# A change to a kernel

A Trainium2 kernel in raw Bass. Each change is traced through the code before it is run; then its result is given, and at the end why.

## The inputs

From the reference program:

~~~python
D_MODEL = 1024
BATCH = 1
SEQ = 256
DEPTH = 2
DEC_BATCH = 8
DEC_SEQ = 4
PAST_LEN = 1024
PAGE_SIZE = 128
N_EVEN = (DEPTH + 1) // 2
N_ODD = DEPTH // 2
D_FF = 2816
EPS = 1e-6
H_A = 8
DH_A = 64
H_IDX = 16
D_IDX = 64
TOPK_MAX = 256
IDX_Q_BLOCK = 64
H_B = 8
DH_B = 64
R_DECAY = 64
R_AAA = 64
R_GATE = 128
D_B_IN = 3 * H_B * DH_B + R_DECAY + R_AAA + R_GATE
LNX_EPS = 64e-5
H_C = 4
DK_C = 64
DV_C = 128
ROPE_BASE = 10000.0
H_D = 4
DK_D = 64
DV_D = 128
CONV_W = 4
CHUNK = 64
D_AB_IN = 3 * H_A * DH_A + H_IDX * D_IDX + D_IDX + H_IDX + D_B_IN
D_AB_OUT = H_A * DH_A + H_B * DH_B
D_CD_IN = 2 * H_C * DK_C + 2 * H_C * DV_C + 2 * H_D * DK_D + 2 * H_D * DV_D + 2 * H_D
D_CD_OUT = H_C * DV_C + H_D * DV_D
kernel_name = 'hybrid_dsa_rwkv7_retnet_mlstm_step'
F32 = jnp.float32
~~~

The reference program's inputs, by name, type and shape:

~~~text
x_prompt: float32 [1, 256, 1024]
x_sample: float32 [8, 4, 1024]
cache_k: float32 [1, 80, 128, 8, 64]
cache_v: float32 [1, 80, 128, 8, 64]
cache_kidx: float32 [1, 80, 128, 64]
state_rwkv: float32 [1, 8, 8, 64, 64]
state_shift: float32 [1, 8, 1792]
state_ret: float32 [1, 8, 4, 64, 128]
state_mlstm_C: float32 [1, 8, 4, 128, 64]
state_mlstm_n: float32 [1, 8, 4, 64]
state_mlstm_m: float32 [1, 8, 4]
state_conv: float32 [1, 8, 3, 512]
page_table: int32 [8, 8]
norm_g: float32 [2, 6, 1024]
ffn_wg: float32 [2, 2, 1024, 2816]
ffn_wu: float32 [2, 2, 1024, 2816]
ffn_wd: float32 [2, 2, 2816, 1024]
ab_w_in: float32 [1, 1024, 4432]
ab_w_out: float32 [1, 1024, 1024]
kidx_g: float32 [1, 64]
rwkv_mu: float32 [1, 1792]
rwkv_w0: float32 [1, 512]
rwkv_w2: float32 [1, 64, 512]
rwkv_a0: float32 [1, 512]
rwkv_a2: float32 [1, 64, 512]
rwkv_g2: float32 [1, 128, 512]
rwkv_kk: float32 [1, 512]
rwkv_ka: float32 [1, 512]
rwkv_rk: float32 [1, 8, 64]
rwkv_lnx_g: float32 [1, 512]
rwkv_lnx_b: float32 [1, 512]
cd_w_in: float32 [1, 1024, 3080]
cd_w_out: float32 [1, 1024, 1024]
ret_gn: float32 [1, 4, 128]
conv_w: float32 [1, 4, 512]
conv_b: float32 [1, 512]
mlstm_if_b: float32 [1, 2, 4]
mlstm_gn: float32 [1, 4, 128]
~~~

## The kernel

This version passes the check below. Parts that the changes do not touch are left out, as marked.

~~~python
from collections import namedtuple
from contextlib import ExitStack
import numpy as np
import concourse.bass as bass
from concourse import mybir
F32 = mybir.dt.float32
I32 = mybir.dt.int32
ALU = mybir.AluOpType
ACT = mybir.ActivationFunctionType
AX_X = mybir.AxisListType.X
P = 128
D_MODEL, D_FF = 1024, 2816
# ... lines 13 to 17 left out
NT = TP + NS
# ... lines 19 to 25 left out
class Chip:
    def __init__(self, nc, ctx, ins, outs):
# ... lines 28 to 46 left out
        self.ident = sb("ident", [P, P])
# ... lines 48 to 71 left out
        psum = ctx.enter_context(nc.psum_tensor("psum", [P, 8, BANK], F32))
# ... lines 73 to 134 left out
def act_mask(act, hi, a):
    return act.activation(hi, a, ACT.Copy)
# ... lines 137 to 189 left out
class Pre:
# ... lines 191 to 196 left out
    def act_high(self, act, n):
        c = self.c
        act.activation(c.xhi[:, n], c.x[:, n], ACT.Copy, scale=c.gains[:, self.gain, n:n + 1]).then_inc(c.xhi_made, 1)
# ... lines 200 to 232 left out
class Tail:
# ... lines 234 to 250 left out
    def pe_between(self, pe, w, a):
# ... lines 252 to 256 left out
        for q in range(4):
            mm = pe.matmul(c.banks[1][:, q * QT:q * QT + QT], c.ident[:, 32 * q:32 * q + 1].to_broadcast([P, P]), self.rpost[:, :], start=True, stop=True)
# ... lines 259 to 277 left out
    def dve(self, dve):
# ... lines 279 to 286 left out
        def scaled(n0, n1):
            r = c.banks[1][:, 0:NT].rearrange("p (a t) -> p a t", a=1).to_broadcast([P, n1 - n0, NT])
# ... lines 289 to 337 left out
def start_stage(c, gain, prefetch):
# ... lines 339 to 349 left out
    def scalar(act):
        for t, n in ((c.ones, "ones"), (c.eps, "eps"), (c.ident, "ident"), (c.half_ones, "half_ones")):
# ... lines 352 to 372 left out
def ffn_stage(c, f, pre, next_gain, prefetch):
# ... lines 374 to 444 left out
    def scalar(act):
# ... lines 446 to 451 left out
        for n in range(KT):
# ... lines 453 to 456 left out
            act.activation(yg[:, n], c.banks[4 + n % 2][:, 0:NT], ACT.Copy, scale=c.gains[:, gain, n:n + 1]).then_inc(y_done, 1)
# ... lines 458 to 549 left out
def project_dve(c, dve, z, z_done, npairs, splits, first, pre):
    def take(u, i=0):
        dve.wait_ge(c.pair_done, i * RING + (first + u + 1))
        dve.tensor_tensor(z[:, bass.ds(i * (2 * RING) + 2 * u, 2)] if not first_round(i) else z[:, 2 * u:2 * u + 2],
                          c.two_banks[bank_pair(u, i)][:, :, 0:NT],
                          c.rstd[:, :].rearrange("p (a t) -> p a t", a=1).to_broadcast([P, 2, NT]),
# ... lines 556 to 574 left out
def project_values(c, pe, pair, tile_done, tiles=(0, 1, 2), ks=range(KT)):
    pe.wait_ge(c.pair_split, pair + 2)
    for i in tiles:
        t0, n = TOK[i]
        for k in ks:
            cols = slice(t0, t0 + n)
# ... lines 581 to 585 left out
TOK = ((0, P), (P, P), (TP, NS))
def token_rstd_pe(c, pe, rt_sum):
    for i, (t0, n) in enumerate(TOK):
        mm = pe.matmul(c.banks[7][0:n, i:i + 1], c.rstd[0:1, t0:t0 + n], c.ones[0:1, 0:1], start=True, stop=True)
# ... lines 590 to 600 left out
def recurrence(c, z, ymix, ymix_lo, idx, A, par, zlast, shared, pages, small, out):
    nc = c.nc
    S = {}
# ... lines 604 to 608 left out
        S[n] = c.stage_sem(n + "_rk")
# ... lines 610 to 645 left out
    B = c.banks
# ... lines 647 to 651 left out
    def bc(ap, shape):
        return ap.to_broadcast(shape)
# ... lines 654 to 668 left out
    def restricted_keys(pool):
        pool.wait_ge(S["x_out"], N_POWERS)
        for h in range(HP):
            pool.tensor_tensor(BKb[:, h], BKt[:, 4, h].rearrange("p (a n) -> p a n", a=1).to_broadcast([P, NB, P]),
                               bmask.rearrange("p (b a) -> p b a", a=1).to_broadcast([P, NB, P]), ALU.mult).then_inc(S["ub_done"], 1)
# ... lines 674 to 678 left out
    def mixing(pool):
# ... lines 680 to 689 left out
        def rates(j0, j1, w):
            return mu[:, j0:j1].rearrange("p (j a) -> p j a", a=1).to_broadcast([P, j1 - j0, w])
# ... lines 692 to 775 left out
    def chunks(dve, ln):
# ... lines 777 to 797 left out
        for it in range(1, 6):
            for g, (m0, m1) in enumerate(GROUPS[it > 1]):
# ... lines 800 to 903 left out
    def chunks_out(act):
        for h in range(HP):
            act.wait_ge(S["lora_sum"], 2 * HP + h + 1)
            act.activation(Gt[:, h], free[h][:, 0:NT], ACT.Copy).then_inc(S["lora_out"], 1)
        act.wait_ge(S["zeroed"], 3)
        for c_ in range(CH):
            act.wait_ge(S["act_grp"], c_ + 1)
            n = L if c_ < 4 else NS
            for q in range(2):
                lo = (1 - q) * 64
                last = act.activation(U[lo:lo + n, c_, q], B[1 + c_ % 3][lo:lo + n, 0:256].rearrange("p (h l) -> p h l", h=HP), ACT.Copy)
            last.then_inc(S["act_out"], 1)
        for c_ in range(CH):
            act.wait_ge(S["act_grp"], CH + c_ + 1)
            act.activation(BKt[:, c_], B[1 + (CH + c_) % 3][:, :].rearrange("p (h l) -> p h l", h=HP), ACT.Copy).then_inc(S["act_out"], 1)
        for c_ in range(CH):
            act.wait_ge(S["dve_grp"], 16 + c_)
            act.activation(AKV[:, c_], B[4 + (15 + c_) % 2][:, 0:256].rearrange("p (h n) -> p h n", h=HP), ACT.Copy).then_inc(S["act_out"], 1)
        n = 0
        for it in range(1, 6):
            src, dst = (it - 1) % 2, it % 2
            for g, (m0, m1) in enumerate(GROUPS[it > 1]):
# ... lines 926 to 928 left out
                act.activation(PW[dst][:, m0:m1], B[g][:, 0:w].rearrange("p (m n) -> p m n", n=L), ACT.Copy).then_inc(S["pw_out"], 1)
                if it < 5:
                    act.wait_ge(S["pwt_sum"], n)
                    act.activation(PWT[dst][:, m0:m1], B[3 + g][:, 0:w].rearrange("p (m n) -> p m n", n=L), ACT.Copy).then_inc(S["pwt_out"], 1)
        for h in range(HP):
            act.activation(e3[:, h], Gt[:, h], ACT.Copy, scale=lng[:, h:h + 1]).then_inc(S["lora_out"], 1)
        act.wait_ge(S["i0_sum"], 1)
        act.activation(I0[:, :, :, :], B[5][:, 0:256].rearrange("p (h a t) -> p h a t", h=HP, a=2), ACT.Copy).then_inc(S["i0_out"], 1)
        def solved(c_, n, bank):
            act.wait_ge(S["sa_sum"], n)
            for q in range(2):
                last = act.activation(U[half(q), c_, q], B[bank][half(q), 0:256].rearrange("p (h l) -> p h l", h=HP), ACT.Copy)
            last.then_inc(S["sa_out"], 1)
        def outputs(c_, n, bank):
            act.wait_ge(S["y_sum"], n)
            w = L if c_ < 4 else NS
            act.activation(yT[:, :, c_ * L:c_ * L + w], B[bank][:, 0:HP * w].rearrange("p (h t) -> p h t", h=HP), ACT.Copy).then_inc(S["y_out"], 1)
# ... lines 946 to 991 left out
    def value_products(pe):
# ... lines 993 to 999 left out
        for c_ in range(CH):
# ... lines 1001 to 1003 left out
            for q in range(2):
                lo = (1 - q) * 64
                for h in range(HP):
                    mm = pe.matmul(B[1 + c_ % 3][lo:lo + n, h * L:h * L + L], v[:, h, c_ * L:c_ * L + n],
                                   c.ident[:, half(q)], start=True, stop=True)
            mm.then_inc(S["act_grp"], 1)
    def chunk_products(pe):
        pe.wait_ge(S["bk_done"], 1)
        for c_ in range(CH):
            pe.wait_ge(S["act_out"], CH + c_ - 2)
            for h in range(HP):
                mm = pe.transpose(B[1 + (CH + c_) % 3][:, h * P:h * P + P], BK[:, h, c_].rearrange("p a l -> p (a l)"), c.ident[:, :])
# ... lines 1016 to 1050 left out
        for it in range(1, 6):
# ... lines 1052 to 1057 left out
            for g, (m0, m1) in enumerate(groups):
# ... lines 1059 to 1074 left out
            for g, (m0, m1) in enumerate(groups):
# ... lines 1076 to 1100 left out
        both = [(h, q) for h in range(HP) for q in range(2)]
# ... lines 1102 to 1118 left out
        def inner(c_, bank, n=L):
# ... lines 1120 to 1135 left out
        for h, q in both:
            mm = pe.matmul(B[4][q * 64:q * 64 + NS, h * L:h * L + L], I0[half(q), h, 0], c.ident[half(q), half(q)], start=True, stop=True)
# ... lines 1138 to 1155 left out
        for h, q in both:
            mm = pe.matmul(B[7][half(q), h * NS:h * NS + NS], c.ident[half(q), half(q)], I0[half(q), h, 1], start=False, stop=True, skip_group_check=True)
# ... lines 1158 to 1228 left out
def dsa_stage(c, z, vtok, ymix, ymix_lo, idx, pre, joined):
# ... lines 1230 to 1235 left out
    S = {n: c.stage_sem(n + "_ds") for n in (
        "ki_sq", "ki_sum", "ki_sd", "ki_done", "wi_done", "qi_done", "qz_zero", "qz_done",
        "ip_sum", "ip_rel", "ip_acc", "is_sum", "is_rel", "is_used", "is_out",
        "tp_max", "tp_rep", "mp_done", "q_moved", "ts_max", "ts_rep", "ms_done",
        "sp_sum", "ri_done", "nb_done", "sp_exp", "pn_done", "pt_sum", "pt_out", "op_sum", "op_out",
        "ks_sum", "ks_out", "mb_sum", "mb_done", "ss_nb", "ss_exp", "ss_norm", "st_sum", "st_out", "pv_sum", "pv_out", "kv_used")}
    kv_landed = [c.stage_sem(f"kv_landed{i}") for i in range(6)]
    S["par_loaded"] = idx.par_loaded
    with ExitStack() as ctx:
# ... lines 1245 to 1296 left out
        B = c.banks
# ... lines 1298 to 1368 left out
        def tensor(pe):
# ... lines 1370 to 1387 left out
            for t in range(2):
                pe.matmul(B[1][:, t * 16:t * 16 + 16], z[0:16, 31, t * P:t * P + P], c.ident[0:16, 0:16], start=True, stop=True)
# ... lines 1390 to 1431 left out
            def probs_out(h):
# ... lines 1433 to 1435 left out
                for kt in range(2):
                    for t in range(2):
                        mm = pe.transpose(B[2 + h % 2][:, kt * TP + t * P:kt * TP + t * P + P], pa[:, h % 2, t, kt * P:kt * P + P], c.ident[:, :])
# ... lines 1439 to 1449 left out
            def key_scores(g):
# ... lines 1451 to 1458 left out
                for ch, (c0, w) in enumerate(CHUNKS):
# ... lines 1460 to 1467 left out
            for h in range(8):
# ... lines 1469 to 1475 left out
                for t in range(2):
                    mm = pe.matmul(out[t], c.ident[:, :], mp[:, t], start=False, stop=True, skip_group_check=True)
# ... lines 1478 to 1497 left out
            def weights_transposed(g):
                pe.wait_ge(S["ss_norm"], g + 1)
                for m in range(3):
# ... lines 1501 to 1503 left out
                    for j in range(4 * m, min(4 * m + 4, 9)):
                        w = P if j < 8 else NS
                        mm = pe.transpose(B[m][0:w, (j - 4 * m) * P:(j - 4 * m + 1) * P], sc[:, g, j * P:j * P + w], c.ident[:, :])
                    mm.then_inc(S["st_sum"], 1)
            def heads_transposed(g):
                pe.wait_ge(S["pv_out"], g + 1)
                for h in range(HP):
                    mm = pe.transpose(B[6 * g][:, h * P:h * P + P], pa_flat[:, g, h * P:h * P + P], c.ident[:, :])
# ... lines 1512 to 1546 left out
        def pt_out(act, h):
# ... lines 1548 to 1550 left out
            act.activation(pt[:, h % 2], B[2 + h % 2][:, :].rearrange("p (k n) -> p k n", k=2), ACT.Copy).then_inc(S["pt_out"], 1)
        def scalar(act):
# ... lines 1553 to 1561 left out
            def value_rows(i):
                n = TOK[i][1]
# ... lines 1564 to 1567 left out
                act.activation(vtok[0:n, i], B[4 + i][0:n, :], ACT.Copy, scale=rt[0:n, i:i + 1]).then_inc(v_done, 1)
# ... lines 1569 to 1571 left out
            for i, (t0, n) in enumerate(TOK):
                act.activation(rt[0:n, i:i + 1], B[7][0:n, i:i + 1], ACT.Copy).then_inc(rt_ready, 1)
# ... lines 1574 to 1592 left out
            def keys_out(g):
                for ch, (c0, w) in enumerate(CHUNKS):
                    act.wait_ge(S["ks_sum"], 4 * g + 4)
                    act.activation(sc[:, g, c0:c0 + w], B[5 + ch][:, 0:w], ACT.Copy).then_inc(S["ks_out"], 1)
            def norm(h):
                act.wait_ge(S["ri_done"], h + 1)
                for t in range(2):
                    ins = act.activation(pa[:, h % 2, t], pa[:, h % 2, t], ACT.Copy, scale=ri[:, h % 2, t:t + 1])
# ... lines 1601 to 1620 left out
            def weights_out(g):
                for m in range(3):
                    act.wait_ge(S["st_sum"], 3 * g + m + 1)
                    if m < 2:
                        act.activation(pts[:, g, 4 * m:4 * m + 4], B[m][:, :].rearrange("p (j r) -> p j r", j=4), ACT.Copy).then_inc(S["st_out"], 1)
                    else:
                        act.activation(pts[0:NS, g, 8], B[m][0:NS, 0:P], ACT.Copy).then_inc(S["st_out"], 1)
            def values_out(g):
                act.wait_ge(S["kv_used"], NB + 2 * g + 3)
                act.activation(pa_flat[:, g], B[5 + g][:, :], ACT.Copy).then_inc(S["pv_out"], 1)
# ... lines 1631 to 1637 left out
        def vector(dve):
# ... lines 1639 to 1647 left out
            dve.tensor_tensor(wsel[:, :, :], wmask[:, :, :], B[1][:, 32:64].rearrange("p (a n) -> p a n", a=1).to_broadcast([P, 4, NS]),
# ... lines 1649 to 1740 left out
            def select():
                dve.tensor_scalar(n_equal[:, :], n_above[:, :], -1.0, float(KS), ALU.mult, ALU.add)
                ln(dve.tensor_tensor_scan(rank[:, :], c.ones[0:NS, 0:1].to_broadcast([NS, KEYS]), iss[:, :], 0.0, ALU.mult, ALU.add))
# ... lines 1744 to 1766 left out
            def masked(g):
                for ch, (c0, w) in enumerate(CHUNKS):
# ... lines 1769 to 1826 left out
def cd_stage(c, z, vtok, ymix, ymix_lo, params, pre, out):
# ... lines 1828 to 1834 left out
    S = {n: c.sem(n + "_cm") for n in (
        "n_loaded", "rs_loaded", "c_loaded", "rot_sum", "rope_done", "qdec_done", "ext_pad", "conv_out", "conv_done", "silu_done",
        "gate_x", "gate_ln", "gate_arg", "gate_exp", "s_sum", "s_out", "kt_sum", "kt_out", "y_sum", "y_out", "rp_sum", "rp_out",
        "vb_done", "rn_sum", "rn_out", "gut_sum", "m_sum", "e_arg", "e_exp", "qk_sum", "a_done", "emj_sum", "emj_out", "sq_sum", "qsc_done",
        "wt_sum", "c_kept", "kd_sum", "kd_out", "num_sum", "h_done", "cp_sum", "cp_out", "kb_done", "cn_sum", "cn_out", "n_sum", "n_out",
        "mean_sum", "yc_done", "yc_sq", "var_sum", "var_sd", "var_rows", "var_all", "var_used", "gates_done", "padded")}
    with ExitStack() as ctx:
# ... lines 1842 to 1859 left out
        floor_t, size_t, share_t = (tmp[:, 0, 12 * j:12 * j + 12] for j in range(3))
        both_sizes = ((P, slice(0, 8)), (NS, slice(8, 12)))
        qdec, qsc, qn = sb("qdec", [P, 2, NS]), sb("qsc", [P, 2, NS]), sb("qn", [P, 2, NS])
        cacc = sb("cacc", [P, 4, NT])
# ... lines 1864 to 1887 left out
        B = c.banks
# ... lines 1889 to 1936 left out
        def gpsimd(pool):
            pool.wait_ge(z_done, 1)
            for i, pad in enumerate((negM_rows[:, :], gem_rows, kw[:, 2], vd[NS:64, 2], vd[64:P, 2])):
# ... lines 1940 to 1946 left out
        def vector(dve):
            def ln(ins):
                c.link(dve, "dve", ins)
            def take(u):
                dve.wait_ge(c.pair_done, first + u + 1)
                dve.tensor_tensor(z[:, 2 * u:2 * u + 2], c.two_banks[bank_pair(u, 0 if u < RING else 1)][:, :, 0:NT],
                                  c.rstd[:, :].rearrange("p (a t) -> p a t", a=1).to_broadcast([P, 2, NT]), ALU.mult).then_inc(z_done, 1)
# ... lines 1954 to 1999 left out
            dve.tensor_tensor(seqs(gsc), m0[:, 1:].rearrange("p (b a) -> p b a", a=1).to_broadcast([4, NB, TS]), seqs(gM), ALU.subtract)
            ln(dve.tensor_tensor(gem, gb, gM, ALU.add))
            dve.tensor_scalar(gws[:, 0:TP], gu[:, 0:TP], gM[:, TP - 1:TP], None, ALU.subtract)
            dve.tensor_tensor(seqs(gws), seqs(gu), gM[:, SEQ::TS].rearrange("p (b a) -> p b a", a=1).to_broadcast([4, NB, TS]), ALU.subtract)
# ... lines 2004 to 2022 left out
            for i in range(4):
                for a in range(4):
                    for dst, src in ((cacc[:, a, 0:TP], ext[:, a, 3 - i:3 - i + TP]), (seqs(cacc[:, a]), es[:, a, :, 3 - i:7 - i])):
# ... lines 2026 to 2032 left out
            def ret_values(hp):
                if hp:
                    dve.wait_ge(S["rn_sum"], 1)
                for p_ in range(2):
                    h = 2 * hp + p_
                    last = dve.tensor_tensor(VB[:, p_], vc[0:NS, 2, h * P:h * P + P].rearrange("p (a e) -> p a e", a=1).to_broadcast([NS, NB, P]),
                                             bm[:, :].rearrange("p (b a) -> p b a", a=1).to_broadcast([NS, NB, P]), ALU.mult)
# ... lines 2040 to 2045 left out
            for i, (t0, n) in enumerate(TOK):
                last = dve.tensor_tensor(kw[0:n, i].rearrange("p (h d) -> p h d", h=4),
                                         B[4 + i // 2][0:n, (i % 2) * 256:(i % 2) * 256 + 256].rearrange("p (h d) -> p h d", h=4),
                                         wS[0:n, i].rearrange("p (h a) -> p h a", a=1).to_broadcast([n, 4, 64]), ALU.mult)
# ... lines 2050 to 2083 left out
            for hp in range(2):
                last = dve.tensor_tensor(seqs_(qn[:, hp]), seqs_(qsc[:, hp]), n0t[:, :, hp:hp + 1].to_broadcast([P, NB, TS]), ALU.mult)
# ... lines 2086 to 2091 left out
            dve.wait_ge(S["emj_sum"], 2)
            dve.wait_ge(S["emj_out"], 1)
            for step in range(3):
                for n, cols in both_sizes:
# ... lines 2096 to 2100 left out
                    else:
                        last = dve.reciprocal(share_t[0:n, cols], size)
                if step < 2:
                    ln(last)
            last.then_inc(S["emj_out"], 1)
# ... lines 2106 to 2120 left out
            for i, (t0, n) in enumerate(TOK):
                last = dve.tensor_tensor(kws[0:n, i].rearrange("p (h d) -> p h d", h=4),
                                         B[4 + i // 2][0:n, (i % 2) * 256:(i % 2) * 256 + 256].rearrange("p (h d) -> p h d", h=4),
                                         wt[0:n, i].rearrange("p (h a) -> p h a", a=1).to_broadcast([n, 4, 64]), ALU.mult)
            last.then_inc(S["kd_out"], 1)
            dve.wait_ge(S["n_loaded"], 32)
            ln(dve.tensor_tensor(n0[:, :].rearrange("p (h d) -> p h d", h=4), n0[:, :].rearrange("p (h d) -> p h d", h=4),
                                 carb[:, :].rearrange("p (h a) -> p h a", a=1).to_broadcast([NB, 4, 64]), ALU.mult))
            for h in range(4):
                normalised(h, 6 + h % 2)
                if h:
                    low_part(h - 1)
            for h in range(4):
                dve.wait_ge(S["num_sum"], h + 1)
                dve.wait_ge(S["emj_out"], 3 + h)
                dve.tensor_tensor(hN[:, 4 + h], B[2 * h][:, 0:NT], cacc[:, h], ALU.mult).then_inc(S["h_done"], 1)
            def sample_state(h, bank):
                dve.wait_ge(S["cn_sum"], h + 1)
                dve.tensor_tensor(c0[:, :, h], c0[:, :, h], B[bank][:, :].rearrange("p (b d) -> p b d", b=NB), ALU.add).then_inc(S["cn_out"], 1)
            for h, bank in zip(range(4, 8), (0, 1, 4, 5)):
                dve.wait_ge(S["mean_sum"], h + 1)
                dve.scalar_tensor_tensor(yc[:, h], B[bank][:, 0:NT], -1.0 / P, hN[:, h], ALU.mult, ALU.add).then_inc(S["yc_done"], 1)
            low_part(3)
            dve.wait_ge(c.pair_masked, first + OUT + 2)
            s1 = (first + OUT + 1) % RING
            low_bits(dve, c.ring_lo[:, s1], c.ring[:, s1], c.whi[:, s1]).then_inc(c.pair_split, 1)
            dve.wait_ge(S["c_kept"], 32)
            sample_state(0, 6)
            sample_state(1, 7)
            dve.wait_ge(S["n_sum"], 1)
            dve.tensor_tensor(n0[:, :], n0[:, :], B[3][0:NB, 0:256], ALU.add).then_inc(S["n_out"], 1)
            reciprocal_rows(1)
            sample_state(2, 2)
            for h in range(4, 8):
                normalised(h, 6 + h % 2)
                if h > 4:
                    low_part(h - 1)
            low_part(7)
            sample_state(3, 3)
        def scalar(act):
            def value_rows(w, i):
                n = TOK[i][1]
                if i < 2:
                    act.wait_ge(v_sum, 2 * w + i + 1)
                else:
                    act.wait_ge(c.pair_done, first + (VC, VD)[w] + 2)
                act.activation(vtok[0:n, 3 * w + i], B[4 + i][0:n, :], ACT.Copy, scale=rt[0:n, i:i + 1]).then_inc(v_done, 1)
            pre.act_sd(act, B[6])
            act.wait_ge(z_done, 1)
            params.load(c, act)
            act.wait_ge(rt_sum, 1)
            for i, (t0, n) in enumerate(TOK):
                act.activation(rt[0:n, i:i + 1], B[7][0:n, i:i + 1], ACT.Copy).then_inc(rt_ready, 1)
            act.wait_ge(rt_ready, 3)
            act.wait_ge(S["gate_x"], 1)
            c.link(act, "act", act.activation(ge, ge, ACT.Exp))
            act.activation(ge, ge, ACT.Ln, bias=c.ones[0:4, 0:1]).then_inc(S["gate_ln"], 1)
            for i in range(3):
                value_rows(0, i)
            act.wait_ge(S["gate_arg"], 1)
            act.activation(gsc[:, TP:NT], gsc[:, TP:NT], ACT.Exp)
            act.activation(gws, gws, ACT.Exp)
            act.activation(car[:, :], car[:, :], ACT.Exp).then_inc(S["gate_exp"], 1)
            for i in range(3):
                value_rows(1, i)
            for h in range(4):
                act.wait_ge(S["y_sum"], h + 1)
                act.activation(hN[:, h], B[h][:, 0:NT], ACT.Copy).then_inc(S["y_out"], 1)
            act.wait_ge(S["conv_done"], 1)
            for a in range(4):
                act.activation(qk[:, a], cacc[:, a], ACT.Silu).then_inc(S["silu_done"], 1)
            for h in range(4):
                act.activation(ymix[:, h], GC[:, h], ACT.Silu).then_inc(S["gates_done"], 1)
            for h in range(4):
                act.wait_ge(S["e_arg"], h + 1)
                act.activation(E[:, h], E[:, h], ACT.Exp)
                act.activation(Es[:, h], Es[:, h], ACT.Exp).then_inc(S["e_exp"], 1)
            act.wait_ge(S["rp_sum"], 1)
            act.activation(rsp[:, :, :], B[4][:, 0:256].rearrange("p (h e) -> p h e", h=2), ACT.Copy).then_inc(S["rp_out"], 1)
            for h in range(4):
                act.wait_ge(S["yc_done"], h + 1)
                act.activation(ysq[:, h], yc[:, h], ACT.Square).then_inc(S["yc_sq"], 1)
            def deviation(i, bank):
                act.wait_ge(S["var_sum"], i + 1)
                act.activation(sd_rows[i][0:8], B[bank][0:8, 0:NT], ACT.Sqrt, scale=1.0 / P, bias=c.eps[0:8, 2:3]).then_inc(S["var_sd"], 1)
            act.wait_ge(S["emj_sum"], 1)
            for n, cols in both_sizes:
                last = act.activation(floor_t[0:n, cols], B[0][0:n, cols], ACT.Exp, scale=-1.0)
            last.then_inc(S["emj_out"], 1)
            deviation(0, 6)
# ... lines 2211 to 2217 stand in the diff
            act.wait_ge(S["kd_out"], 1)
            act.wait_ge(S["rn_sum"], 2)
            for b in range(NB):
                act.activation(KB[:, :, b], kws[0:NS, 2].rearrange("p (h d) -> p h d", h=4), ACT.Copy, scale=bm[:, b:b + 1]).then_inc(S["kb_done"], 1)
            def high_part(h):
                act.wait_ge(ymix_made, h + 1)
                act_mask(act, c.xhi[:, h], ymix[:, h]).then_inc(ymix_high, 1)
            for h in range(4):
                high_part(h)
            shares(2, 3)
            act.wait_ge(wt_made, 1)
            act.wait_ge(S["c_loaded"], 32)
            for h in range(4):
                for b in range(NB):
                    act.activation(c0[:, b, h], c0[:, b, h], ACT.Copy, scale=carp[:, h, b:b + 1]).then_inc(S["c_kept"], 1)
            s1 = (first + OUT + 1) % RING
            act.wait_ge(c.ring_landed[s1], 16 * ((first + OUT + 1) // RING + 1))
            act.wait_ge(c.pair_masked, first + OUT + 1)
            act_mask(act, c.whi[:, s1], c.ring[:, s1]).then_inc(c.pair_masked, 1)
            act.wait_ge(S["cp_sum"], 1)
            act.activation(csp[:, :, :], B[2][:, 0:256].rearrange("p (h d) -> p h d", h=4), ACT.Copy).then_inc(S["cp_out"], 1)
            for h in range(4, 8):
                act.wait_ge(S["yc_done"], h + 1)
                act.activation(ysq[:, h], yc[:, h], ACT.Square).then_inc(S["yc_sq"], 1)
            deviation(1, 0)
            act.wait_ge(S["n_sum"], 1)
            act.wait_ge(S["n_out"], 1)
            act.activation(nsp[:, :], B[3][0:1, 256:512], ACT.Copy).then_inc(S["n_out"], 1)
            for h in range(4, 8):
                high_part(h)
        def tensor(pe):
            sg_ = dict(skip_group_check=True)
            BLOCKS = ((0, TP, 0, P), (TP, P, P, P), (ST_COLS, NS, TP, NS))
            def values(w, tiles):
                project_values(c, pe, first + (VC, VD)[w], lambda i, mm: mm.then_inc(*((v_sum, 1) if i < 2 else (c.pair_done, 2))), tiles)
            project_pe(c, pe, z_done, npairs, first, pre)
            pe.wait_ge(c.pair_split, first + GATES + 1)
            pe.wait_ge(z_done, npairs - 1)
            for k in range(KT):
                mm = pair_products(c, pe, B[0], first, GATES, 0, k)
            mm.then_inc(c.pair_done, 1)
            token_rstd_pe(c, pe, rt_sum)
            values(0, (0,))
            pe.wait_ge(params.loaded, 16 * params.n)
            pe.wait_ge(z_done, npairs)
            pe.wait_ge(gates_raw, 1)
            for i in range(4):
                pe.matmul(B[i][:, 0:NT], rot[:, :], z[:, i], start=True, stop=True).then_inc(S["rot_sum"], 1)
            values(0, (1, 2))
            pe.wait_ge(S["rope_done"], 4)
            for hp in range(2):
                for o, w, s0, n in BLOCKS:
                    for p_ in range(2):
                        mm = pe.matmul(B[2 * hp + p_][0:n, o:o + w], K[half(p_), hp, s0:s0 + n], Q[half(p_), hp, s0:s0 + w], start=True, stop=True)
                        if s0 == TP:
                            mm.then_inc(S["s_sum"], 1)
            pe.wait_ge(v_done, 3)
            values(1, (0,))
            values(1, (1, 2))
            pe.wait_ge(S["qdec_done"], 1)
            pe.wait_ge(S["rs_loaded"], 16)
            for hp in range(2):
                pe.wait_ge(S["s_out"], 2 * hp + 2)
                two = (2 * hp, 2 * hp + 1)
                v_ = {h: vc[:, :, h * P:h * P + P] for h in two}
                for h in two:
                    pe.matmul(B[h][:, 0:TP], v_[h][:, 0], scT[:, h, 0:TP], start=True, stop=False, **sg_)
                    pe.matmul(B[h][:, P:TP], v_[h][:, 1], scT[:, h, TP:ST_COLS], start=False, stop=True, **sg_)
                for h in two:
                    pe.matmul(B[h][:, TP:NT], v_[h][0:NS, 2], scs[:, h], start=False, stop=False, **sg_)
                for b in range(NB):
                    o = TP + b * TS
                    for h in two:
                        mm = pe.matmul(B[h][:, o:o + TS], rs0[half(h % 2), b, hp], qdec[half(h % 2), hp, b * TS:b * TS + TS], start=False, stop=True, **sg_)
                mm.then_inc(S["y_sum"], 2)
            pe.wait_ge(S["gate_arg"], 1)
            for i, (t0, n) in enumerate(TOK):
                mm = pe.matmul(B[7][0:n, 4 * i:4 * i + 4], gu[:, t0:t0 + n], c.ident[0:4, 0:4], start=True, stop=True)
            mm.then_inc(S["gut_sum"], 1)
            pe.wait_ge(v_done, 5)
            for i, (t0, n) in enumerate(TOK):
                for hp in range(2):
                    o = (i % 2) * 256 + hp * P
                    mm = pe.transpose(B[4 + i // 2][0:n, o:o + P], K[:, hp, t0:t0 + n], c.ident[:, :])
            mm.then_inc(S["kt_sum"], 1)
            pe.wait_ge(v_done, 6)
            for h in range(4):
                if h >= 1:
                    pe.wait_ge(S["e_arg"], max(h - 1, 1))
                pe.matmul(B[6 + h % 2][:, 0:NT], sel[:, h], negM_rows[:, :], start=True, stop=True).then_inc(S["m_sum"], 1)
            pe.wait_ge(S["kt_out"], 1)
            for h in range(4):
                hf, hp = half(h % 2), h // 2
                for i in range(2):
                    mm = pe.matmul(B[4][hf, hp * P:hp * P + P], kw[:, i, h * 64:h * 64 + 64], vc[:, i, h * P:h * P + P], start=(i == 0), stop=(i == 1))
            mm.then_inc(S["rp_sum"], 1)
            pe.wait_ge(S["e_arg"], 4)
            def ret_states(hp):
                pe.wait_ge(S["vb_done"], hp + 1)
                if hp:
                    pe.wait_ge(S["rn_out"], 2)
                for m in range(2):
                    for p_ in range(2):
                        h = 2 * hp + p_
                        mm = pe.matmul(B[6 + m][half(p_), :], kw[:, 2, h * 64:h * 64 + 64],
                                       VB_rows[:, p_, 4 * m:4 * m + 4].rearrange("p b e -> p (b e)"), start=True, stop=True)
                mm.then_inc(S["rn_sum"], 1)
            def query_keys(hp):
                if hp:
                    pe.wait_ge(S["a_done"], 2)
                for o, w, s0, n in BLOCKS:
                    for p_ in range(2):
                        mm = pe.matmul(B[4 + p_][0:n, o:o + w], qk[half(p_), 2 + hp, s0:s0 + n], qk[half(p_), hp, s0:s0 + w], start=True, stop=True)
                        if s0 == TP:
                            mm.then_inc(S["qk_sum"], 1)
            ret_states(0)
            pe.wait_ge(S["silu_done"], 4)
            pe.wait_ge(S["rp_out"], 1)
            query_keys(0)
            for h in range(4):
                pe.wait_ge(S["y_out"], h + 1)
                pe.matmul(B[h][:, 0:NT], c.ones[:, :], hN[:, h], start=True, stop=True).then_inc(S["mean_sum"], 1)
            ret_states(1)
            query_keys(1)
            pe.wait_ge(S["rn_out"], 4)
            pe.wait_ge(S["gate_exp"], 1)
            for hp in range(2):
                mm = pe.matmul(B[6][:, hp * NS:hp * NS + NS], selq[:, hp], gsc[:, TP:NT], start=True, stop=True)
            mm.then_inc(S["sq_sum"], 1)
            for i, (t0, n) in enumerate(TOK):
                mm = pe.matmul(B[7][0:n, 4 * i:4 * i + 4], gws[:, t0:t0 + n], c.ident[0:4, 0:4], start=True, stop=True)
            for h in range(4):
                mm = pe.matmul(B[7][:, 16 + h * NB:16 + h * NB + NB], sel[0:4, h], car[:, :], start=True, stop=True)
            mm = pe.matmul(B[7][0:NB, 64:68], car[:, :], c.ident[0:4, 0:4], start=True, stop=True)
            mm.then_inc(S["wt_sum"], 1)
            def squares(hs, out):
                for h in hs:
                    pe.wait_ge(S["yc_sq"], h + 1)
                    mm = pe.matmul(out, head_cols[:, h], ysq[:, h], start=(h == hs[0]), stop=(h == hs[-1]), **sg_)
                mm.then_inc(S["var_sum"], 1)
            def spread(h, bank):
                pe.wait_ge(S["var_rows"], h // 4 + 1)
                pe.matmul(B[bank][:, 0:NT], head_rows[:, h], sd_rows[h // 4], start=True, stop=True).then_inc(S["var_all"], 1)
            pe.wait_ge(S["qsc_done"], 1)
            pe.wait_ge(S["yc_done"], 4)
            for i, (t0, n) in enumerate(TOK):
                mm = pe.matmul(B[0][0:n, 4 * i:4 * i + 4], gem[:, t0:t0 + n], c.ident[0:4, 0:4], start=True, stop=True)
            mm.then_inc(S["emj_sum"], 1)
            squares(range(4), B[6][0:8, 0:NT])
            pe.wait_ge(S["a_done"], 4)
            for h in range(4):
                one = c.ones[:, 0:1]
                pe.matmul(B[1][:, h:h + 1], scT[:, 4 + h, 0:P], one, start=True, stop=True)
                pe.matmul(B[1][:, 4 + h:5 + h], scT[:, 4 + h, P:TP], one, start=True, stop=False)
                pe.matmul(B[1][:, 4 + h:5 + h], scT[:, 4 + h, TP:ST_COLS], one, start=False, stop=True)
            for h in range(4):
                if h % 2 == 0:
                    pe.matmul(B[1][0:NS, 8 + h:10 + h], qn[:, h // 2], c.half_ones[:, 0:P:64], start=True, stop=False)
                mm = pe.matmul(B[1][0:NS, 8 + h:9 + h], scs[:, 4 + h], c.ones[0:NS, 0:1], start=False, stop=h % 2 == 1)
            mm.then_inc(S["emj_sum"], 1)
            for i, (t0, n) in enumerate(TOK):
                for hp in range(2):
                    o = (i % 2) * 256 + hp * P
                    mm = pe.transpose(B[4 + i // 2][0:n, o:o + P], qk[:, 2 + hp, t0:t0 + n], c.ident[:, :])
            mm.then_inc(S["kd_sum"], 1)
            spread(0, 6)
            spread(1, 7)
# ... lines 2385 to 2393 stand in the diff
                    v_ = vd[:, :, h * P:h * P + P]
                    pe.matmul(B[2 * h][:, 0:TP], v_[:, 0], scT[:, 4 + h, 0:TP], start=True, stop=False, **sg_)
                    pe.matmul(B[2 * h][:, P:TP], v_[:, 1], scT[:, 4 + h, TP:ST_COLS], start=False, stop=True, **sg_)
                if hp == 0:
                    for h in (2, 3):
# ... lines 2399 to 2409 stand in the diff
                    o = TP + b * TS
                    for h in two:
                        mm = pe.matmul(B[2 * h][:, o:o + TS], c0t[half(h % 2), b, hp], qsc[half(h % 2), hp, b * TS:b * TS + TS], start=False, stop=True, **sg_)
                        if b == NB - 1:
                            mm.then_inc(S["num_sum"], 1)
            def mean(h, bank):
                pe.wait_ge(S["h_done"], h - 3)
                pe.matmul(B[bank][:, 0:NT], c.ones[:, :], hN[:, h], start=True, stop=True).then_inc(S["mean_sum"], 1)
            def sample_state(h, bank):
                pe.matmul(B[bank][:, :], vd[:, 2, h * P:h * P + P], KB_rows[:, h].rearrange("p b d -> p (b d)"), start=True, stop=True).then_inc(S["cn_sum"], 1)
            pe.wait_ge(S["padded"], 5)
            pe.wait_ge(S["h_done"], 2)
            mean(4, 0)
            mean(5, 1)
            for h in range(4):
                for i in range(2):
                    mm = pe.matmul(B[2][:, h * 64:h * 64 + 64], vd[:, i, h * P:h * P + P], kws[:, i, h * 64:h * 64 + 64], start=(i == 0), stop=(i == 1))
            mm.then_inc(S["cp_sum"], 1)
            mean(6, 4)
            pe.matmul(B[3][0:NB, 0:256], bm[:, :], kws[0:NS, 2], start=True, stop=True)
            for i in range(2):
                mm = pe.matmul(B[3][0:1, 256:512], c.ones[:, 0:1], kws[:, i], start=(i == 0), stop=(i == 1))
            mm.then_inc(S["n_sum"], 1)
            mean(7, 5)
            pe.wait_ge(S["kb_done"], NB)
            sample_state(0, 6)
            sample_state(1, 7)
            squares(range(4, 8), B[0][0:8, 0:NT])
            pe.wait_ge(S["cp_out"], 1)
            sample_state(2, 2)
            pe.wait_ge(S["n_out"], 2)
            sample_state(3, 3)
            pe.wait_ge(S["cn_out"], 2)
            spread(4, 6)
            spread(5, 7)
            for n in (0, 1):
                for k in range(4):
                    out.product(pe, n, k)
            for h in (6, 7):
                pe.wait_ge(S["var_used"], h - 1)
                spread(h, 6 + h % 2)
            for n in (2, 3):
                for k in range(4):
                    out.product(pe, n, k)
            for k in range(4, KT):
                for n in range(4):
                    out.product(pe, n, k)
            pe.wait_ge(S["cn_out"], 4)
    c.pairs += npairs + 5
    return Stage(sync, tensor, scalar, vector, gpsimd)
class JoinedOut:
    def __init__(self, c, name, first, ymix_lo, banks):
        self.c, self.name, self.first, self.ymix_lo, self.banks = c, name, first, ymix_lo, banks
        self.pairs_split = 4 if name == "ab_out" else 2
        self.out_sum, self.slot_free = c.sem(f"out_sum_{name}"), c.sem(f"states_stored_{name}")
        self.ymix_made, self.ymix_high, self.ymix_split = (c.sem(f"ymix_{n}_{name}") for n in ("made", "high", "split"))
    def product(self, pe, n, k):
        c, s = self.c, (self.first + n // 2) % RING
        if k == 0:
            pe.wait_ge(c.pair_split, self.first + n // 2 + 1)
        if n == 0 or k < 4:
            pe.wait_ge(self.ymix_split, k + 1)
        mm = three_products(pe, c.banks[self.banks[n]][:, 0:NT], c.whi[:, s, n % 2, k], c.ring_lo[:, s, n % 2, k], c.xhi[:, k], self.ymix_lo[:, k],
                            k == 0, k == KT - 1)
        if k == KT - 1:
            mm.then_inc(*((c.pair_done, 1) if n % 2 else (self.out_sum, 1)))
def out_stage(c, name, ymix, ymix_lo, gain, next_gain, prefetch, sent=0, joined=None):
    y_done, y_squared, ysq_added = c.y_done, c.y_squared, c.ysq_added
    y0, y1 = KT * c.tails, (KT - 1) * c.tails
    if joined is None:
        out_sum, ymix_high, ymix_split = c.sem(f"out_sum_{name}"), c.sem(f"ymix_high_{name}"), c.sem(f"ymix_split_{name}")
        out_banks = [4 + n % 2 for n in range(KT)]
    else:
        out_sum, out_banks = joined.out_sum, joined.banks
    first = c.pairs
    own = 0 if joined is None else 4
    with ExitStack() as ctx:
        y2 = c.sb(f"y2_{name}", [P, 2, NT], ctx=ctx)
        yg = c.sb(f"yg_{name}", [P, KT, NT], ctx=ctx)
        ysq = c.sb(f"ysq_{name}", [P, NT], ctx=ctx)
        tail = Tail(c, name, yg, ysq[:, :], y2[:, (KT - 1) % 2], 1.0, next_gain, ctx)
    def sync(sp):
        send_pairs(c, sp, c.ins["w_" + name], sent, 4 - sent)
        for u in range(RING + 1):
            prefetch(sp, u)
    def tensor(pe):
        for n in range(own, KT):
            s = (first + n // 2) % RING
            if n % 2 == 0:
                pe.wait_ge(c.pair_split, first + n // 2 + 1)
            if n >= own + 2:
                pe.wait_ge(y_done, y0 + n - 1)
            for k in range(KT):
                if n == 0:
                    pe.wait_ge(ymix_split, k + 1)
                mm = three_products(pe, c.banks[out_banks[n]][:, 0:NT], c.whi[:, s, n % 2, k], c.ring_lo[:, s, n % 2, k], c.xhi[:, k], ymix_lo[:, k],
                                    k == 0, k == KT - 1)
            mm.then_inc(*((c.pair_done, 1) if n % 2 else (out_sum, 1)))
        tail.pe(pe, ysq_added, y_squared, y0, c.banks[6])
        tail.pe_between(pe, ymix_lo[:, KT - 1, 0:P], ymix_lo[:, KT - 1])
    def scalar(act):
        if joined is None:
# ... lines 2512 to 2514 left out
        for n in range(KT):
# ... lines 2516 to 2522 left out
            act.activation(yg[:, n], c.banks[out_banks[n]][:, 0:NT], ACT.Copy, scale=c.gains[:, gain, n:n + 1]).then_inc(y_done, 1)
# ... lines 2524 to 2694 left out
def lay_out(i):
# ... lines 2696 to 2699 left out
    m["ident"] = np.eye(P, dtype=np.float32)
# ... lines 2701 to 2750 left out
~~~

## The check

Each version is built for the chip and then run in the instruction-level simulator with its race detector on. The run must end, and the outputs must be finite and agree with the reference within bounds. A version can fail by a data race, a semaphore race, a deadlock, NaN or inf, wrong values, a read of memory that it has not written, or a refusal by the build. The simulator fills memory that was never written with NaN and refuses most reads of bytes that still belong to an earlier tile.

## Change 1, to the kernel above

~~~diff
--- before.py
+++ after.py
@@ -2211,7 +2211,7 @@
             def shares(*heads):
                 for h in heads:
                     act.wait_ge(S["emj_sum"], 3 + h)
-                    act.activation(cacc[:, h], B[2 * h + 1][:, 0:NT], ACT.Copy).then_inc(S["emj_out"], 1)
+                    act.activation(cacc[:, h], B[2 * (h % 2) + 1][:, 0:NT], ACT.Copy).then_inc(S["emj_out"], 1)
             for h in range(4):
                 act.activation(ymix[:, 4 + h], OG[:, h], ACT.Sigmoid).then_inc(S["gates_done"], 1)
             shares(0, 1)
@@ -2385,9 +2385,17 @@
             pe.wait_ge(S["qsc_done"], 1)
             pe.wait_ge(S["c_loaded"], 32)
             pe.wait_ge(S["emj_out"], 1)
+            def share_spread(h):
+                for i, (t0, n) in enumerate(TOK):
+                    mm = pe.matmul(B[2 * (h % 2) + 1][:, t0:t0 + n], share_t[0:n, 4 * i + h:4 * i + h + 1].to_broadcast([n, P]), c.ident[0:n, 0:n],
+                                   start=True, stop=True, **sg_)
+                mm.then_inc(S["emj_sum"], 1)
             for hp in range(2):
                 two = (2 * hp, 2 * hp + 1)
                 if hp:
+                    for h in two:
+                        pe.wait_ge(S["emj_out"], 1 + h)
+                        share_spread(h)
                     pe.wait_ge(S["kd_out"], 1)
                     pe.wait_ge(S["var_used"], 4)
                 for h in two:
@@ -2399,11 +2407,8 @@
                         pe.wait_ge(S["var_used"], h - 1)
                         spread(h, 6 + h % 2)
                     pe.wait_ge(S["emj_out"], 2)
-                for h in two:
-                    for i, (t0, n) in enumerate(TOK):
-                        mm = pe.matmul(B[2 * h + 1][:, t0:t0 + n], share_t[0:n, 4 * i + h:4 * i + h + 1].to_broadcast([n, P]), c.ident[0:n, 0:n],
-                                  start=True, stop=True, **sg_)
-                    mm.then_inc(S["emj_sum"], 1)
+                    share_spread(0)
+                    share_spread(1)
                 for h in two:
                     pe.matmul(B[2 * h][:, TP:NT], vd[0:NS, 2, h * P:h * P + P], scs[:, 4 + h], start=False, stop=False, **sg_)
                 for b in range(NB):
~~~

### Trace

1. The diff, in order.
 - Hunk 1, scalar `shares`: the source bank goes from `B[2 * h + 1]` (1, 3, 5, 7) to `B[2 * (h % 2) + 1]` (1, 3, 1, 3). The destination `cacc[:, h]`, the wait `emj_sum >= 3 + h` and the increment of `emj_out` stay.
 - Hunk 2, tensor: a new helper `share_spread(h)` writes bank 1 or 3 and increments `emj_sum`. At `hp == 1`, for h = 2, 3, `emj_out >= 1 + h` is awaited and the helper called, ahead of the `kd_out` and `var_used` waits.
 - Hunk 3, tensor: the common loop over `two` goes. `share_spread(0)` and `share_spread(1)` follow `pe.wait_ge(S["emj_out"], 2)` in the `hp == 0` branch.

2. Does the helper alter the operands? The matmul has the same `share_t[0:n, 4 * i + h:4 * i + h + 1].to_broadcast([n, P])` against `c.ident[0:n, 0:n]`, with `start=True, stop=True`. The three outputs cover columns 0:128, 128:256 and 256:288 of one bank. The Trainium skill's PSUM page says a `first_mm` matmul clears bits, not data, over the bank; nothing accumulates onto these columns, so all three pieces survive. Output is fp32, 288 columns, inside one bank. The operands are legal and unchanged.

3. `emj_sum` counts. The `gem` transposes give 1, the size sums give 2, both on PE. Then `share_spread(0)` gives 3, (1) gives 4, (2) gives 5, (3) gives 6. Scalar waits 3, 4, 5, 6 for heads 0 to 3. Every increment is from PE in program order, so the counts are unambiguous.

4. `emj_out` counts. Scalar's `floor_t` gives 1 and Vector's last reciprocal gives 2, after its own wait for 1. `shares(0)` gives 3, `shares(1)` 4, `shares(2)` 5, `shares(3)` 6. No share can start before PE has seen 2, so 3 and above come from scalar alone. PE's new waits are 1 + 2 = 3 and 1 + 3 = 4. Vector waits 3 + h = 3, 4, 5, 6. No semaphore race here.

5. Is there a cycle? At `hp == 1` PE waits for 4, which needs `shares(0, 1)` on scalar. Those follow `deviation(0, 6)` and the `OG` sigmoids and need `emj_sum` 3 and 4, both already posted by PE in the `hp == 0` branch. Scalar waits on nothing from `hp == 1` before them. `kd_out`, which scalar awaits next, is raised by Vector. No printed wait makes a cycle.

6. Reuse of banks 1 and 3 between the two pairs. `share_spread(2)` writes bank 1 after `emj_out >= 3`, the increment attached to scalar's read of bank 1 for head 0. `share_spread(3)` writes bank 3 after `emj_out >= 4`, attached to the read for head 1. Both closed by `pe.wait_ge(S["emj_out"], 1 + h)`.

7. First use of banks 1 and 3. Bank 1 held the size sums that Vector reads before its reciprocals; `emj_out >= 2` orders that. Bank 3 held the retention mean for head 3, read by the `yc` instruction; PE passed `pe.wait_ge(S["yc_done"], 4)`. Both are free.

8. Who writes banks 1 and 3 after head 2's and head 3's shares are put there? After the `hp` loop PE runs `pe.wait_ge(S["padded"], 5)`, `pe.wait_ge(S["h_done"], 2)`, `mean(4, 0)`, `mean(5, 1)`. The last writes `B[1][:, 0:NT]` with its own wait `h_done >= 5 - 3 = 2`. Bank 1 now holds head 2's share until `shares(2)` has read it. Does `h_done >= 2` imply that read?

9. `h_done` is raised by Vector: `dve.wait_ge(S["num_sum"], h + 1)`, `dve.wait_ge(S["emj_out"], 3 + h)`, then the multiply. The count of 2 needs heads 0 and 1, so `emj_out` 3 and 4. The read of head 2's share raises 5. Nothing in `h_done >= 2` depends on 5. Before the change bank 1 held head 0's share, whose read raised 3, so the same wait covered it; head 2 sat in bank 5, next written by `mean(7, 5)` behind `h_done >= 4`.

10. Might another path order it? Scalar's order is `shares(0, 1)`, wait `kd_out`, wait `rn_sum`, eight `KB` activations, `high_part(0..3)`, then `shares(2, 3)`. Vector runs `normalised` for heads 0 to 3 with `low_part(0..2)`, then the head multiplies. The waits inside `low_part` are not printed; at most they could tie Vector to `high_part`, which precedes `shares(2)` on scalar. So they do not order the read of bank 1. `kb_done` is awaited by PE only after `mean(7, 5)`, and those activations also precede `shares(2)`.

11. `padded` is raised by gpsimd in lines left out. The printed part shows it padding `negM_rows`, `gem_rows`, `kw` and `vd`, and nothing printed ties that to scalar's fifth `emj_out`. Its waits cannot be checked.

12. By hand: Vector finishes heads 0 and 1 and `h_done` becomes 2. PE has issued the `hp == 1` products and passes the wait. Scalar may still be at `high_part(3)` or at its copy `cacc[:, 2]` from `B[1]`. PE's `mean(5, 1)` writes the same 288 columns of bank 1 on all partitions. A write and a read on two engines are unordered: scalar can read the mean in place of the share, and the skill's PSUM page calls simultaneous access to one bank and quadrant by two engines a collision.

13. Bank 3 likewise. After `mean(6, 4)`, which waits `h_done >= 3` and so implies `emj_out` 5, PE writes `B[3][0:NB, 0:256]` and then `B[3][0:1, 256:512]`. Head 3's share there is released by `emj_out` 6. No printed wait covers it, so a second unordered pair stands.

14. Remaining places. `B[2]` for `cp_sum` needs Vector's read of head 1's numerator, given by `h_done >= 2`. Banks 4 and 6 for `hp == 1` numerators keep `kd_out` and `var_used >= 4` ahead of them. `cacc[:, h]` is still read by Vector after `emj_out >= 3 + h`. These hold.

15. Weighing: counts agree, no cycle shows and operands are legal. The missing order between `mean(5, 1)` and `shares(2)` on bank 1 is met first, then the one on bank 3. Wrong values for head 6 could follow, but the race detector should report the unordered accesses whichever goes first in time. A data race is the forecast, with some doubt left by the unseen `padded` waits.

Verdict before the run: it fails with a data race (chance of passing: 5 in 100).

### Result

The version failed with a data race.

~~~text
PsumBankConflict: PSUM bank conflict (core 0): PE WRITE(psum) and the earlier Activation READ(psum) both use PSUM bank 1, partitions 0-31, and nothing orders them: the earlier instruction is Activation instruction #540 and engine PE is only synchronized with Activation instructions through #538.
Prior Instruction I-12149 : ACT Activation wait:S[emj_sum_cm]>=5 out=[dt.float32@cacc_cm_6775_set+576:[[1152, 128], [1, 288]]] in=[dt.float32@psum_set+512:[[4096, 128], [1, 288]], 0, 1, 0] func=ActivationFunctionType.Copy  update:S[emj_out_cm]++1
Current Instruction I-10434 :  PE Matmult wait:S[h_done_cm]>=2 out=[dt.float32@psum_set+512:[[4096, 128], [1, 288]]] in=[dt.float32@x_hi_50_set+1440:[[2304, 128], [1, 288]], dt.float32@ones_57_set:[[128, 128], [1, 128]]] start_tensor_calc=True stop_tensor_calc=True tile_size=(128, 128) tile_position=(0, 0)  update:S[mean_sum_cm]++1
~~~

## Trying a fix

Steps 8 and 9 found it. Activation I-12149, with `emj_sum_cm>=5`, is `shares(2)` reading bank 1; Matmult I-10434, with `h_done_cm>=2`, is `mean(5, 1)`. PE knows Activation only through #538, not #540. Step 13's bank 3 pair needs the same cure with count 6.

~~~diff
--- before.py
+++ after.py
@@ -2426,4 +2426,5 @@
             pe.wait_ge(S["h_done"], 2)
             mean(4, 0)
+            pe.wait_ge(S["emj_out"], 5)
             mean(5, 1)
             for h in range(4):
@@ -2432,4 +2433,5 @@
             mm.then_inc(S["cp_sum"], 1)
             mean(6, 4)
+            pe.wait_ge(S["emj_out"], 6)
             pe.matmul(B[3][0:NB, 0:256], bm[:, :], kws[0:NS, 2], start=True, stop=True)
             for i in range(2):
~~~

Counts 5 and 6 of `emj_out` ride on scalar's reads of banks 1 and 3 for heads 2 and 3, so each PE overwrite now follows its read. PE has already posted `emj_sum` 5 and 6, and scalar's printed waits before those reads need nothing later from PE, so a cycle is unlikely. Banks 5 and 7 keep `kd_out` and `var_used` ahead of their next writes. The left-out waits in `low_part` and the output banks remain the small risk. Chance of passing: 92 in 100.

The patched version passed the check.

The run confirms that the two waits, `emj_out` 5 before `mean(5, 1)` and 6 before the first write to `B[3]`, let the kernel pass; it was not run on a chip. They cure the fault and keep the change. `mean(5, 1)` and the `cp_sum` products can no longer run before head 2's share is read. The wait for 6 was not tested alone.

## Why change 1 failed

The rule is in the message and on the Trainium skill's PSUM page: two engines on one bank and quadrant must be ordered, and colliding reads mostly get wrong data, so a chip is exposed too (not run).

Before the change, bank 1 held head 0's share, released at `emj_out` 3. Heads 2 and 3 had banks 5 and 7, whose next writes, `mean(7, 5)` and `sample_state(1, 7)`, came behind `h_done >= 4`.

The trace in hindsight. The forecast was right. Steps 8 to 10 decided it. The result settles step 10's doubt about the unprinted waits in `low_part` and step 11's about `padded`: PE is synchronized through #538, short of #540. Both steps rested on left-out lines and said so. The bank 3 fault of step 13 is not named by the message; by the code it holds, since `mean(6, 4)` waits `h_done >= 3`, which implies `emj_out` 5, and head 3's read raises 6. The patched version does not have it, because `pe.wait_ge(S["emj_out"], 6)` precedes the write. The wrong values for head 6 were not observed, since the race detector reported first.

To carry over. When a change moves a value into a PSUM bank that is written again later, find the writes of that bank that can come next and check that the waits ahead of each, its own or earlier ones, imply that the new last reader is done; a wait that covered the bank's former reader may stop one or more counts short.
